# A change to a kernel

A Trainium2 kernel in raw Bass for eight cores. Each change is traced through the code before it is run; then its result is given, and at the end why.

## The reference

~~~python
import jax, jax.numpy as jnp
from jax import lax
import numpy as np
D_MODEL = 1024
BATCH = 8
SEQ = 8192
DEPTH = 1
DEC_BATCH = 16
DEC_SEQ = 32
PAST_LEN = 2048
CHUNK = 64
SGU_CHUNK = 128
N_SGU_HEADS = 4
SGU_WIDTH = D_MODEL // 2
SGU_HEAD_DIM = SGU_WIDTH // N_SGU_HEADS
N_CONV_GROUPS = 4
CONV_WIDTH = D_MODEL // 2
CONV_K = 3
MIX_WIDTH = SGU_WIDTH + CONV_WIDTH
IN_PROJ = 2 * SGU_WIDTH + 3 * CONV_WIDTH
N_MEM = 256
N_MEM_HEADS = 4
MEM_HEAD_DIM = D_MODEL // N_MEM_HEADS
D_FF = -(-8 * D_MODEL // (3 * 256)) * 256
ALPHA = (2.0 * DEPTH) ** 0.25
BETA = (8.0 * DEPTH) ** -0.25
LN_EPS = 1e-5
kernel_name = 'hybrid_sgu_shortconv_memxattn_step'
def _layernorm(x, g, b):
    xf = x.astype(jnp.float32)
    mu = jnp.mean(xf, axis=-1, keepdims=True)
    xc = xf - mu
    var = jnp.mean(jnp.square(xc), axis=-1, keepdims=True)
    return (xc * lax.rsqrt(var + LN_EPS) * g + b).astype(x.dtype)
def _chunk_mask(n):
    idx = jnp.arange(n) // CHUNK
    return idx[None, :] <= idx[:, None]
def _sgu_prompt(u, v, w_s, b_s):
    bsz, s = v.shape[0], v.shape[1]
    n = s // SGU_CHUNK
    w = jnp.where(_chunk_mask(SGU_CHUNK)[None], w_s, 0.0).astype(v.dtype)
    vc = v.reshape(bsz, n, SGU_CHUNK, N_SGU_HEADS, SGU_HEAD_DIM)
    mixed = jnp.einsum('hij,bnjhc->bnihc', w, vc) + b_s.T[None, None, :, :, None]
    return u * mixed.reshape(u.shape)
def _sgu_sample(u, v, w_s, b_s):
    t = v.shape[1]
    w = jnp.where(_chunk_mask(t)[None], w_s[:, :t, :t], 0.0).astype(v.dtype)
    mixed = jnp.einsum('hij,bjhc->bihc', w, v) + b_s[:, :t].T[None, :, :, None]
    return u * mixed
def _layer(x, conv_prev, mem_k, mem_v, sgu_fn,
           w_in, sgu_ln_g, sgu_ln_b, w_s, b_s, w_conv, w_out, ln_mix_g, ln_mix_b,
           w_q, w_mem_o, ln_mem_g, ln_mem_b,
           w_gate, w_up, w_down, ln_ffn_g, ln_ffn_b):
    bsz, s, _ = x.shape
    z = x @ w_in
    u, v, gb, gc, xin = jnp.split(
        z, np.cumsum([SGU_WIDTH, SGU_WIDTH, CONV_WIDTH, CONV_WIDTH]).tolist(), axis=-1)
    u = u.reshape(bsz, s, N_SGU_HEADS, SGU_HEAD_DIM)
    v = _layernorm(v.reshape(bsz, s, N_SGU_HEADS, SGU_HEAD_DIM), sgu_ln_g, sgu_ln_b)
    a_out = sgu_fn(u, v, w_s, b_s).reshape(bsz, s, SGU_WIDTH)
    cx = gc * xin
    cat = jnp.concatenate([conv_prev, cx], axis=1)
    conv = (cat[:, 0:s] * w_conv[0] + cat[:, 1:s + 1] * w_conv[1]
            + cat[:, 2:s + 2] * w_conv[2])
    conv_state = cat[:, -(CONV_K - 1):]
    b_out = gb * conv
    mix = jnp.concatenate([a_out, b_out], axis=-1) @ w_out
    x = _layernorm(ALPHA * x + mix, ln_mix_g, ln_mix_b)
    q = (x @ w_q).reshape(bsz, s, N_MEM_HEADS, MEM_HEAD_DIM)
    sc = jnp.einsum('bshd,bmhd->bhsm', q, mem_k).astype(jnp.float32) * (MEM_HEAD_DIM ** -0.5)
    p = jax.nn.softmax(sc, axis=-1).astype(x.dtype)
    o = jnp.einsum('bhsm,bmhd->bshd', p, mem_v).reshape(bsz, s, D_MODEL)
    x = _layernorm(ALPHA * x + o @ w_mem_o, ln_mem_g, ln_mem_b)
    f = (jax.nn.silu(x @ w_gate) * (x @ w_up)) @ w_down
    x = _layernorm(ALPHA * x + f, ln_ffn_g, ln_ffn_b)
    return x, conv_state, v
def setup_inputs(seed: int = 0) -> dict:
    key = jax.random.key(seed)
    ks = iter(jax.random.split(key, 40))
    nrm = lambda shape, scale: jax.random.normal(next(ks), shape, jnp.float32) * scale
    gain = lambda shape: 1.0 + nrm(shape, 0.01)
    L = DEPTH
    return {
        'x_prompt': nrm((BATCH, SEQ, D_MODEL), 1.0),
        'x_sample': nrm((DEC_BATCH, DEC_SEQ, D_MODEL), 1.0),
        'cache_mem_k': nrm((L, DEC_BATCH, N_MEM, N_MEM_HEADS, MEM_HEAD_DIM), 1.0),
        'cache_mem_v': nrm((L, DEC_BATCH, N_MEM, N_MEM_HEADS, MEM_HEAD_DIM), BETA),
        'state_conv': nrm((L, DEC_BATCH, CONV_K - 1, CONV_WIDTH), 1.0),
        'mem_prompt': nrm((BATCH, N_MEM, D_MODEL), 1.0),
        'w_in': nrm((L, D_MODEL, IN_PROJ), D_MODEL ** -0.5),
        'sgu_ln_g': gain((L, N_SGU_HEADS, SGU_HEAD_DIM)),
        'sgu_ln_b': nrm((L, N_SGU_HEADS, SGU_HEAD_DIM), 0.01),
        'w_s': nrm((L, N_SGU_HEADS, SGU_CHUNK, SGU_CHUNK), SGU_CHUNK ** -0.5),
        'b_s': gain((L, N_SGU_HEADS, SGU_CHUNK)),
        'w_conv': nrm((L, CONV_K, CONV_WIDTH), CONV_K ** -0.5),
        'w_out': nrm((L, MIX_WIDTH, D_MODEL), BETA * MIX_WIDTH ** -0.5),
        'ln_mix_g': gain((L, D_MODEL)),
        'ln_mix_b': nrm((L, D_MODEL), 0.01),
        'w_q': nrm((L, D_MODEL, D_MODEL), D_MODEL ** -0.5),
        'w_mem_k': nrm((L, D_MODEL, D_MODEL), D_MODEL ** -0.5),
        'w_mem_v': nrm((L, D_MODEL, D_MODEL), BETA * D_MODEL ** -0.5),
        'w_mem_o': nrm((L, D_MODEL, D_MODEL), BETA * D_MODEL ** -0.5),
        'ln_mem_g': gain((L, D_MODEL)),
        'ln_mem_b': nrm((L, D_MODEL), 0.01),
        'w_gate': nrm((L, D_MODEL, D_FF), D_MODEL ** -0.5),
        'w_up': nrm((L, D_MODEL, D_FF), D_MODEL ** -0.5),
        'w_down': nrm((L, D_FF, D_MODEL), BETA * D_FF ** -0.5),
        'ln_ffn_g': gain((L, D_MODEL)),
        'ln_ffn_b': nrm((L, D_MODEL), 0.01),
    }
def reference(x_prompt, x_sample, cache_mem_k, cache_mem_v, state_conv, mem_prompt,
              w_in, sgu_ln_g, sgu_ln_b, w_s, b_s, w_conv, w_out, ln_mix_g, ln_mix_b,
              w_q, w_mem_k, w_mem_v, w_mem_o, ln_mem_g, ln_mem_b,
              w_gate, w_up, w_down, ln_ffn_g, ln_ffn_b):
    hp, hs = x_prompt, x_sample
    bp = x_prompt.shape[0]
    mk_p, mv_p, cv_p, cv_s, sv_s = [], [], [], [], []
    for l in range(DEPTH):
        shared = (w_in[l], sgu_ln_g[l], sgu_ln_b[l], w_s[l], b_s[l], w_conv[l], w_out[l],
                  ln_mix_g[l], ln_mix_b[l], w_q[l], w_mem_o[l], ln_mem_g[l], ln_mem_b[l],
                  w_gate[l], w_up[l], w_down[l], ln_ffn_g[l], ln_ffn_b[l])
        mk = (mem_prompt @ w_mem_k[l]).reshape(bp, N_MEM, N_MEM_HEADS, MEM_HEAD_DIM)
        mv = (mem_prompt @ w_mem_v[l]).reshape(bp, N_MEM, N_MEM_HEADS, MEM_HEAD_DIM)
        pad = jnp.zeros((bp, CONV_K - 1, CONV_WIDTH), hp.dtype)
        hp, cp, _ = _layer(hp, pad, mk, mv, _sgu_prompt, *shared)
        hs, cs, vs = _layer(hs, state_conv[l], cache_mem_k[l], cache_mem_v[l], _sgu_sample, *shared)
        mk_p.append(mk); mv_p.append(mv); cv_p.append(cp); cv_s.append(cs); sv_s.append(vs)
    mem_k_prompt = jnp.stack(mk_p)
    mem_v_prompt = jnp.stack(mv_p)
    conv_prompt = jnp.stack(cv_p)
    conv_sample = jnp.stack(cv_s)
    sgu_v_sample = jnp.stack(sv_s)
    return (hp, hs, mem_k_prompt, mem_v_prompt, conv_prompt, conv_sample, sgu_v_sample)
~~~

## The kernel

This version passes the check below. Parts that the changes do not touch are left out, as marked.

~~~python
import contextlib
import numpy as np
import concourse.bass as bass
import concourse.mybir as mybir
from concourse.bass_utils import run_bass_kernel_spmd
F32 = mybir.dt.float32
BF16 = mybir.dt.bfloat16
AF = mybir.ActivationFunctionType
ALU = mybir.AluOpType
D = 1024
DFF = 2816
ALPHA = 2.0 ** 0.25
EPS = 1e-5
NCORES = 8
# ... lines 15 to 32 left out
        self.dma = dma
        self.stream = stream
        self.cnt = 0
class Sched:
# ... lines 37 to 40 left out
    def op(self, eng, fn, reads=(), writes=(), dma=None, extra_deps=()):
# ... lines 42 to 72 left out
    def emit(self, final_wait_eng="sync"):
# ... lines 74 to 98 left out
        with contextlib.ExitStack() as st:
            sems = {e: st.enter_context(nc.semaphore("s_" + e)) for e in COMPUTE}
            dsems = {s: st.enter_context(nc.semaphore("d_" + s)) for s in self.stream_cnt}
            block = st.enter_context(nc.Block())
            for e in QUEUES:
# ... lines 104 to 106 left out
                def body(eng, ops=ops, e=e):
                    waited = {}
                    dwaited = {}
                    for o in ops:
                        best, dmadeps = o.deps
                        for pe_, d in best.items():
                            if waited.get(pe_, 0) < d.sig:
                                eng.wait_ge(sems[pe_], d.sig)
                                waited[pe_] = d.sig
                        for s, c in dmadeps.items():
                            if dwaited.get(s, 0) < c:
# ... lines 118 to 120 left out
                        if o.dma:
# ... lines 122 to 124 left out
                    if e == final_wait_eng:
                        for s, c in self.stream_cnt.items():
                            if dwaited.get(s, 0) < c:
                                eng.wait_ge(dsems[s], c)
# ... lines 129 to 137 stand in the diff
    tab = {"in_v": 4096}
    for m in range(4):
        tab["in_c%d" % m] = 4096
    for nm in ("out", "q", "qT", "mo", "mk", "mv"):
        for h in range(2):
            tab["%s%d" % (nm, h)] = 4096
    for j in range(11):
        tab["gu%d" % j] = 4096
    for h in range(2):
        for p, nk in enumerate((8, 8, 6)):
            tab["d%d%d" % (h, p)] = nk * 512
    return tab
SMP = ("q0", "q1", "sk", "sv", "mo0", "mo1")
def sample_tile(NT):
    return min(6, NT - 2)
# ... lines 153 to 164 stand in the diff
        if t < NT - 1:
            sa += ["in_v"]
        sb += ["gu%d" % j for j in range(11)]
        if t < NT - 1:
            sb += DN
        if t + 1 == ST:
            sb += ["mo0", "mo1"]
    return sa + DN[:4], sb + DN[4:]
def build(NT, debug=False):
    nc = bass.Bass("TRN2", target_bir_lowering=False)
    SEQ = NT * 512
# ... lines 176 to 208 left out
    ST = sample_tile(NT)
    with contextlib.ExitStack() as st:
        def T(name, shape, dt):
            return st.enter_context(nc.sbuf_tensor(name, shape, dt))
        rings = [[T("ringA%d" % i, [128, 4096], BF16) for i in range(NA)], [T("ringB%d" % i, [128, 4096], BF16) for i in range(NB)]]
        xbuf = [T("xbuf%d" % i, [128, 4, D], F32) for i in range(2)]
        F = [T("feat%d" % i, [128, 8, 512], BF16) for i in range(2)]
        F1 = T("F1", [128, 8, 512], BF16)
        hT = T("hT", [128, NKF, 512], BF16)
# ... lines 218 to 220 left out
        lng = [T("lng%d" % i, [128, D], F32) for i in range(3)]
# ... lines 222 to 226 left out
        wT = T("wT", [128, 4, 128], BF16)
# ... lines 228 to 252 left out
        S = Sched(nc)
        op = S.op
        B = {}
        def buf(name, excl=False):
            if name not in B:
                B[name] = Buf(name, excl)
            return B[name]
        b_bank = [buf("bank%d" % i, True) for i in range(8)]
        b_rings = [[buf("ringA%d" % i) for i in range(NA)], [buf("ringB%d" % i) for i in range(NB)]]
        b_hT = [buf("hT%d" % i) for i in range(NKF)]
        b_hTs = [buf("hTs%d" % i) for i in range(NKF)]
        b_F1 = [[buf("F1_%d_%d" % (c, s)) for s in range(4)] for c in range(8)]
        b_F1s = [buf("F1s_%d" % c) for c in range(8)]
        clock = [0]
        zone = [range(8)]
        pairs = [(0, 2, 4, 6)]
# ... lines 269 to 292 left out
            turn["row"] += 1
            return row[i], buf("row%d" % i)
        def mm(out, lhsT, rhs, start, stop, reads, writes):
# ... lines 296 to 301 stand in the diff
            s.x, s.bx = xbuf[t % 2][:, j, :], buf("xb%d_%d" % (t % 2, j))
            cols = slice(j * 128, (j + 1) * 128)
# ... lines 304 to 309 stand in the diff
            s.yst = "yst%d_%d" % (t % 2, j)
            s.sample = False
            return s
        def sample_sub():
            s = Sub()
            s.j, s.SP = 4, 64
            s.x, s.bx = xs_sb[:, :], buf("xs_sb")
# ... lines 317 to 322 stand in the diff
            s.yst = "ysts"
            s.sample = True
            return s
        op("gpsimd", lambda e: e.memset(ident[:], 0.0), writes=[buf("ident")])
        op("gpsimd", lambda e: e.affine_select(out=ident[:], in_=ident[:], compare_op=ALU.not_equal, fill=1.0,
                                                base=0, pattern=[[-1, 128]], channel_multiplier=1),
# ... lines 329 to 336 stand in the diff
        op("scalar", lambda e: e.dma_start(out=wst[:, 0:512], in_=wsT), writes=[b_wst], dma="c_ws")
        op("scalar", lambda e: e.dma_start(out=ws2[32:64, 0:512], in_=wsT[0:32, :]), writes=[b_ws2], dma="c_w2")
        op("scalar", lambda e: e.dma_start(out=cs_sb[:].rearrange("p a b -> p (a b)"), in_=cst), writes=[buf("cs_sb")], dma="c_cs")
        op("scalar", lambda e: e.dma_start(out=bsb[:].rearrange("p a b -> p (a b)"), in_=b_s[0:1, :].to_broadcast([128, 512])),
           writes=[buf("bsb")], dma="c_bs")
        def load_ln(i):
            op("scalar", lambda e: e.dma_start(out=lng[i][:], in_=ln_g[i][0:1, :].to_broadcast([128, D])),
               writes=[buf("lng%d" % i)], dma="c_lg%d" % i)
            op("scalar", lambda e: e.dma_start(out=lnb[i][:], in_=ln_b[i][0:1, :].to_broadcast([128, D])),
               writes=[buf("lnb%d" % i)], dma="c_lb%d" % i)
        def load_sample():
            op("scalar", lambda e: e.dma_start(out=xs_sb[:], in_=xs), writes=[buf("xs_sb")], dma="c_xs")
            op("gpsimd", lambda e: e.dma_start(out=FXs[:].rearrange("p a b -> p (a b)"), in_=xsT), writes=[buf("FXs")], dma="xsT")
        wst3 = wst[:, 0:512].rearrange("p (h i) -> p h i", h=4)
        op("vector", lambda e: e.tensor_copy(out=wT[:], in_=wst3), reads=[b_wst], writes=[buf("wT")])
# ... lines 352 to 358 left out
        def gating_bias():
# ... lines 360 to 363 left out
            for h in range(4):
                op("vector", lambda e, h=h: e.scalar_tensor_tensor(out=bss[:, h, :], in0=bk2[:, h * 32:(h + 1) * 32], scalar=cs_sb[:, h, 8:9],
                                                                   in1=bsb[:, h, 0:32], op0=ALU.mult, op1=ALU.add),
                   reads=[bb2, buf("cs_sb"), buf("bsb")], writes=[buf("bss")])
            for h in range(4):
                op("vector", lambda e, h=h: e.scalar_tensor_tensor(out=bsb[:, h, :], in0=bk[:, h * 128:(h + 1) * 128], scalar=cs_sb[:, h, 8:9],
                                                                   in1=bsb[:, h, :], op0=ALU.mult, op1=ALU.add),
# ... lines 371 to 375 left out
        def cast_ahead(n):
            if n in frow:
                r = frow[n]
                op("gpsimd", lambda e: e.dma_start(out=fsc[r], in_=skd if n == "sk" else svd), writes=[buf("fsc%d" % r)], dma="y_" + n)
            else:
# ... lines 381 to 386 stand in the diff
            while loaded[q] <= min(upto, len(seqs[q]) - 1):
# ... lines 388 to 393 stand in the diff
                    r = frow[n]
                    op("sync", lambda e, tile=tile, r=r: e.dma_start(out=tile[:], in_=fsc[r]),
                       reads=[buf("fsc%d" % r)], writes=[bt], dma="r" + sn)
                    continue
                r, nv = prow[n], tab[n]
                uses = sum(x.count(n) for x in seqs)
                times[n] = times.get(n, 0) + 1
                first = min(TURN.get(n, 1), uses)
                if times[n] <= first and n not in early:
                    op("gpsimd", lambda e, tile=tile, r=r, nv=nv: e.dma_start(out=tile[:, 0:nv], in_=wpk[r, :, 0:nv]),
                       writes=[bt], dma="p" + sn)
                    if times[n] == first and uses > first and n[:2] != "mo":
                        back[q, i] = lambda tile=tile, r=r, nv=nv, bt=bt, sn=sn: op(
                            "sync", lambda e: e.dma_start(out=wsc[r, :, 0:nv], in_=tile[:, 0:nv]),
                            reads=[bt], writes=[buf("wsc%d" % r)], dma="w" + sn)
                    continue
                op("sync", lambda e, tile=tile, r=r, nv=nv: e.dma_start(out=tile[:, 0:nv], in_=wsc[r, :, 0:nv]),
                   reads=[buf("wsc%d" % r)], writes=[bt], dma="r" + sn)
        def use_piece(name, q=0, ahead=None):
            i = used[q]
            assert seqs[q][i] == name, (i, seqs[q][i], name)
            used[q] += 1
            if (q, i) in back:
                back.pop((q, i))()
# ... lines 418 to 427 stand in the diff
               writes=[buf("F%d_%d" % (i, j)) for j in range(4)], dma="xT%d" % i)
        def resid_half(s, bk, bb, half, li):
            sl = slice(half * 512, (half + 1) * 512)
            SP, j = s.SP, s.j
            bS = buf("st2_%d_%d" % (li, j))
            op("vector", lambda e: e.scalar_tensor_tensor(out=s.x[0:SP, sl], in0=s.x[0:SP, sl], scalar=ALPHA, in1=bk[0:SP, :],
                                                          op0=ALU.mult, op1=ALU.add), reads=[bb, s.bx], writes=[s.bx])
            op("vector", lambda e: e.bn_stats(out=st2[0:SP, li, j, half * 6:(half + 1) * 6], in_=s.x[0:SP, sl]),
               reads=[s.bx], writes=[bS])
        def ln_rstd(s, li):
            SP, j = s.SP, s.j
            bS, bM, bV, bR = [buf("%s_%d_%d" % (n, li, j)) for n in ("st2", "mv2", "ve2", "rs2")]
# ... lines 440 to 450 left out
        def ln_shift(s, li):
            SP, j = s.SP, s.j
            bR = buf("rs2_%d_%d" % (li, j))
# ... lines 454 to 472 left out
        def x_to_feat(s):
            to_feat(s.row, s.brow, s.SP, s.F0, [s.bF0])
        def proj_resid(s, pcs, src, b_src, li):
            SP = s.SP
            for half in range(2):
                rg, brg = pcs[half]
                brg = brg if isinstance(brg, list) else [brg]
                bk, bb = take()
                order = (0, 4, 1, 5, 2, 6, 7, 3) if li == 0 else range(8)
                for n, kc in enumerate(order):
                    mm(bk[0:SP, :], src[:, kc, :], rg[:, kc * 512:(kc + 1) * 512], n == 0, n == 7, [b_src[kc]] + brg, [bb])
                resid_half(s, bk, bb, half, li)
                give(bb)
            ln_full(s, li)
        def in_v(s, pc):
            rg, brg = pc
            SP, j = s.SP, s.j
            bk, bb = take()
            for kc in range(8):
                mm(bk[0:SP, :], s.FX[:, kc, :], rg[:, kc * 512:(kc + 1) * 512], kc == 0, kc == 7, [s.bFX, brg], [bb])
            s.vbank = bk, bb
        def v_stats(s):
            SP, j = s.SP, s.j
            bk, bb = s.vbank
            bS, bM, bV, bR, bN = [buf("%s_%d" % (n, j)) for n in ("st6", "mv4", "ve4", "rs4", "nm4")]
            for h in range(4):
                op("vector", lambda e, h=h: e.bn_stats(out=st6[0:SP, j, h, :], in_=bk[0:SP, h * 128:(h + 1) * 128]), reads=[bb], writes=[bS])
            for h in range(4):
                op("vector", lambda e, h=h: e.bn_aggr(out=mv4[0:SP, j, h, :], in_=st6[0:SP, j, h, :]), reads=[bS], writes=[bM])
            op("vector", lambda e: e.tensor_scalar(out=ve4[0:SP, j, :], in0=mv4[0:SP, j, :, 1], scalar1=EPS, scalar2=None, op0=ALU.add),
               reads=[bM], writes=[bV])
            op("gpsimd", lambda e: e.tensor_tensor(out=rs4[0:SP, j, :], in0=ve4[0:SP, j, :], in1=mhalf[0:SP, :], op=ALU.pow),
               reads=[bV, buf("mhalf")], writes=[bR])
        def v_norm(s):
            SP, j = s.SP, s.j
            bk, bb = s.vbank
            bM, bR, bN = [buf("%s_%d" % (n, j)) for n in ("mv4", "rs4", "nm4")]
            if not s.sample:
# ... lines 511 to 519 stand in the diff
            op("sync", lambda e: e.dma_start(out=g_[0:64, 0:512], in_=sgu_g[0:1, :].to_broadcast([64, 512])), writes=[bg], dma="c_g")
            op("sync", lambda e: e.dma_start(out=b_[0:64, 0:512], in_=sgu_b[0:1, :].to_broadcast([64, 512])), writes=[bb_], dma="c_b")
            for h in range(4):
                hs = slice(h * 128, (h + 1) * 128)
                op("vector", lambda e, h=h, hs=hs: e.tensor_scalar(out=n_[0:64, hs], in0=bk[0:64, hs], scalar1=mv4[0:64, j, h, 0:1],
                                                                   scalar2=rs4[0:64, j, h:h + 1], op0=ALU.subtract, op1=ALU.mult),
                   reads=[bb, bM, bR], writes=[bn])
            give(bb)
            op("scalar", lambda e: e.activation(out=v_ln_s[:], in_=n_[0:64, 0:512], func=AF.Copy), reads=[bn], writes=[buf("v_lns")])
            op("vector", lambda e: e.tensor_tensor(out=g_[0:64, 0:512], in0=n_[0:64, 0:512], in1=g_[0:64, 0:512], op=ALU.mult),
               reads=[bn, bg], writes=[bg])
            op("vector", lambda e: e.tensor_tensor(out=b_[0:64, 0:512], in0=g_[0:64, 0:512], in1=b_[0:64, 0:512], op=ALU.add),
               reads=[bg, bb_], writes=[bb_])
            op("sync", lambda e: e.dma_start(out=sv_o, in_=b_[0:64, 0:512]), reads=[bb_], dma="o_sv")
# ... lines 534 to 543 stand in the diff
            sg, bsg = take_scr()
            cx, bcx = take_scr()
            acc, bac = take_scr()
            us, bus = take_scr()
            op("vector", lambda e: e.scalar_tensor_tensor(out=sg[:, 0:512].rearrange("p (s i) -> p s i", s=4), in0=b0.rearrange("p (s i) -> p s i", s=4),
                                                          scalar=cs_sb[:, m, 7:8], in1=bsb[:, m:m + 1, :].to_broadcast([128, 4, 128]),
                                                          op0=ALU.mult, op1=ALU.add),
               reads=[bb0, buf("bsb"), buf("cs_sb")], writes=[bsg])
            for g in range(4):
                bk, bb = take()
                bks.append((bk, bb))
                for kc in range(8):
                    w = rg[:, kc * 512 + g * 128:kc * 512 + (g + 1) * 128]
                    mm(bk[:, :], w, FX[:, kc, :], kc == 0, kc == 7, bFX + [brg], [bb])
                    if smp:
                        mm(bs_[:, g * 64:(g + 1) * 64], w, FXs[:, kc, :], kc == 0, kc == 7, [buf("FXs"), brg], [bbs])
                if g == 0:
                    op("scalar", lambda e, bk=bk: e.activation(out=cx[:, 2:514], in_=bk, func=AF.Copy), reads=[bb], writes=[bcx])
            (bgc, bbgc), (bgb, bbgb), (bu, bbu) = bks[1:]
            op("scalar", lambda e: e.activation(out=us[:, 0:512], in_=bu, func=AF.Copy), reads=[bbu], writes=[bus])
            op("vector", lambda e: e.tensor_copy(out=cx[:, 0:2], in_=halo_p[:, m, :]), reads=[buf("halo_p")], writes=[bcx])
            op("vector", lambda e: e.tensor_tensor(out=cx[:, 2:514], in0=bgc, in1=cx[:, 2:514], op=ALU.mult),
               reads=[bbgc, bcx], writes=[bcx])
            op("vector", lambda e: e.tensor_scalar(out=acc[:, 0:512], in0=cx[:, 0:512], scalar1=cs_sb[:, m, 4:5], scalar2=None, op0=ALU.mult),
               reads=[bcx, buf("cs_sb")], writes=[bac])
            for q in (1, 2):
                op("vector", lambda e, q=q: e.scalar_tensor_tensor(out=acc[:, 0:512], in0=cx[:, q:q + 512], scalar=cs_sb[:, m, 4 + q:5 + q],
# ... lines 571 to 580 stand in the diff
            (s1, b1), (s2, b2), (s3, b3), (s4, b4) = [take_scr() for q in range(4)]
            xi_, us_, ac_, sg_ = s2[:, 0:64], s4[:, 0:64], s3[:, 0:64], s1[:, 0:64]
            op("scalar", lambda e: e.activation(out=xi_, in_=bs_[:, 0:64], func=AF.Copy), reads=[bbs], writes=[b2])
            op("scalar", lambda e: e.activation(out=us_, in_=bs_[:, 192:256], func=AF.Copy), reads=[bbs], writes=[b4])
# ... lines 585 to 588 left out
            op("vector", lambda e: e.tensor_tensor(out=cxs[:, :, 2:34], in0=v3(bs_[:, 64:128]), in1=v3(xi_), op=ALU.mult),
               reads=[bbs, b2], writes=[bcs])
            op("vector", lambda e: e.tensor_scalar(out=v3(ac_), in0=cxs[:, :, 0:32], scalar1=cs_sb[:, m, 4:5], scalar2=None, op0=ALU.mult),
# ... lines 592 to 608 left out
        def softmax_rows(s, pair, bb2, r0, r1):
            j = s.j
            bN, bD, bR = buf("nmx%d" % j), buf("den%d" % j), buf("rdn%d" % j)
# ... lines 612 to 623 left out
        def scores(s, pcs):
            pair, got = take(True)
            for (bk, bbk), (rg, brg) in zip(got, pcs):
                brg = brg if isinstance(brg, list) else [brg]
                for kc in range(8):
                    mm(bk[:, :], s.F0[:, kc, :], rg[:, kc * 512:(kc + 1) * 512], kc == 0, kc == 7, [s.bF0] + brg, [bbk])
            s.row, s.brow = take_row()
            bb2 = [b for a, b in got]
            softmax_rows(s, pair, bb2, 0, 128)
            give(*bb2)
        def p_to_feat(s):
            to_feat(s.row, s.brow, s.SP, s.F1, s.bF1)
        def sample_q(s):
            for n in range(2):
                rg, brg = use_piece("q%d" % n)
# ... lines 639 to 646 left out
        def sample_softmax(s):
            rg, brg = use_piece("sk", 0, 1)
# ... lines 649 to 660 left out
        def sample_o(s):
            rg, brg = use_piece("sv")
# ... lines 663 to 676 left out
        def gate_up(t, f, pc, smp):
            rg, brg = pc
# ... lines 679 to 693 left out
            sg, bsg = take_scr()
# ... lines 695 to 697 left out
            if smp:
                s1, b1 = take_scr()
# ... lines 700 to 721 left out
        def down_half(subs, half):
            was, zone[0] = zone[0], range(4)
            bks = [take() for s in subs[:4]]
            zone[0] = (7,)
            bks += [take() for s in subs[4:]]
            zone[0] = was
            def lazy():
                for p in range(3):
                    yield use_piece("d%d%d" % (half, p), 1)
            gen = down_mms(subs, bks, lazy())
            def d(n):
                for _ in range(n):
                    if next(gen) == NKF:
                        for s, (bk, bb) in zip(subs, bks):
                            down_resid(s, bk, bb, half)
                        if half == 0:
                            for s in subs:
                                down_stats(s, 0)
            return d
        def ln3_steps(s):
# ... lines 742 to 745 left out
            def c():
                ln_shift(s, 2)
                op("sync", lambda e: e.dma_start(out=s.y, in_=s.x[0:SP]), reads=[s.bx], dma=s.yst)
            return [a, lambda: ln_scale(s, 2), c]
        def skew(lists):
            out = []
            n = max([len(x) + i for i, x in enumerate(lists)] or [0])
            for k in range(n):
                for i, x in enumerate(lists):
                    if 0 <= k - i < len(x):
                        out.append(x[k - i])
            return out
        KT = hT[:, 0:4, :].rearrange("p a b -> p (a b)").rearrange("p (c m) -> p c m", c=8)
# ... lines 759 to 767 stand in the diff
                    m = q * 2 + i
                    for kc in range(8):
                        mm(bk[:, i * 256:(i + 1) * 256], rg[:, kc * 512 + m * 128:kc * 512 + (m + 1) * 128], memb[:, kc, :],
                           kc == 0, kc == 7, b_mem + [brg], [bb])
                c = n * 4 + q * 2
                sg, bsg = take_scr()
                op("scalar", lambda e, bk=bk, sg=sg: e.activation(out=sg[:, 0:512], in_=bk, func=AF.Copy), reads=[bb], writes=[bsg])
                op("vector", lambda e, bk=bk, c=c: e.tensor_copy(out=KT[:, c:c + 2, :], in_=bk.rearrange("p (c m) -> p c m", c=2)),
                   reads=[bb], writes=bKT)
                give(bb)
                op("sync", lambda e, sg=sg, c=c: e.dma_start(
# ... lines 779 to 785 stand in the diff
                for hh in range(2):
                    for dc in range(2):
                        o = (hh * 2 + dc) * 1024 + dm * 128
                        mm(bk[:, hh * 256:(hh + 1) * 256], rg[:, o:o + 128], KT[:, n * 4 + hh * 2 + dc, :], dc == 0, dc == 1,
                           bKT + [brg], [bb])
                op("scalar", lambda e, bk=bk, dm=dm: e.activation(out=dst[:, dm * 512:(dm + 1) * 512], in_=bk, func=AF.Copy, scale=1.0 / 16.0),
# ... lines 792 to 799 stand in the diff
                bk, bb = take()
                for dc in range(2):
                    kc = h * 2 + dc
                    mm(bk[:, :], KT[:, kc, mc * 128:(mc + 1) * 128], rg[:, kc * 512:(kc + 1) * 512], dc == 0, dc == 1,
                       bKT + [brg], [bb])
                op("scalar" if i % 2 else "vector",
                   (lambda e, bk=bk, i=i: e.activation(out=dst[:, i * 512:(i + 1) * 512], in_=bk, func=AF.Copy)) if i % 2 else
                   (lambda e, bk=bk, i=i: e.tensor_copy(out=dst[:, i * 512:(i + 1) * 512], in_=bk)),
# ... lines 808 to 869 stand in the diff
            if 1 < t < NT:
                steps += [lambda j=j: load_x(t, j) for j in range(4)]
            nf = [0]
# ... lines 873 to 876 left out
            def f(n=1, quiet=False):
                for _ in range(n):
                    if nf[0] == NKF:
                        return
                    if nf[0] % 2 == 0:
                        pcf[0] = use_piece("gu%d" % (nf[0] // 2), 1)
                    gate_up(t - 1, nf[0], pcf[0], smp_f)
                    nf[0] += 1
                    if not quiet:
                        step()
            if t == NT:
                x_to_feat(prev[2])
                x_to_feat(prev[3])
                f(NKF)
                while steps:
                    step()
                pcs = [use_piece(n, 0, 3) for n in DN[:4]] + [use_piece(n, 1) for n in DN[4:]]
                for s in prev:
                    for half in range(2):
                        bk, bb = take()
                        for k in down_mms([s], [(bk, bb)], pcs[half * 3:half * 3 + 3]):
                            pass
                        down_resid(s, bk, bb, half)
                        if half == 0:
                            down_stats(s, 0)
# ... lines 902 to 907 stand in the diff
            x_to_feat(prev[2])
            in_v(subs[0], pc)
            x_to_feat(prev[3])
            in_v(subs[1], pc)
            if smp_f:
                x_to_feat(prev[4])
            v_stats(subs[0])
            v_stats(subs[1])
            v_norm(subs[0])
            f(1, True)
            in_v(subs[2], pc)
            v_norm(subs[1])
            v_stats(subs[2])
            in_v(subs[3], pc)
# ... lines 922 to 938 left out
            if t == NT - 1:
                op("sync", lambda e: e.dma_start(out=cvp_o, in_=halo_p[:].rearrange("p a b -> p (a b)")), reads=[buf("halo_p")], dma="o_cp")
            if smp:
                op("sync", lambda e: e.dma_start(out=cvs_o, in_=halo_s[:].rearrange("p a b -> p (a b)")), reads=[buf("halo_s")], dma="o_cs")
            pc = [use_piece("out0"), use_piece("out1")]
            for j in range(4):
                proj_resid(subs[j], pc, subs[j].F1, subs[j].bF1, 0)
                f(2)
                if j:
                    x_to_feat(subs[j - 1])
            if smp:
                proj_resid(ss, pc, ss.F1, ss.bF1, 0)
# ... lines 951 to 958 stand in the diff
            scores(subs[0], pc)
            x_to_feat(subs[3])
            if smp:
                x_to_feat(ss)
            d(5)
            scores(subs[1], pc)
            d(6)
            p_to_feat(subs[0])
            scores(subs[2], pc)
            d(5)
            p_to_feat(subs[1])
            scores(subs[3], pc)
# ... lines 971 to 976 left out
            pc = [use_piece("vw0"), use_piece("vw1")]
# ... lines 978 to 998 left out
            done, prev = prev, subs + ([ss] if smp else [])
# ... lines 1000 to 1004 left out
    if NT not in _CACHE:
# ... lines 1006 to 1065 left out
def run(inputs, NT):
# ... lines 1067 to 1069 left out
    R = res.results
    y_prompt = np.stack([R[c]["y_prompt"] for c in range(NCORES)]).reshape(NCORES, NT * 512, D)
    y_sample = np.concatenate([R[c]["y_sample"].reshape(2, 32, D) for c in range(NCORES)], axis=0)
    mk = np.stack([R[c]["mem_k_prompt"].reshape(D, 256).T.reshape(256, 4, 256) for c in range(NCORES)])[None]
    mv = np.stack([R[c]["mem_v_prompt"].reshape(D, 256).T.reshape(256, 4, 256) for c in range(NCORES)])[None]
    cvp = np.stack([R[c]["conv_prompt"].reshape(128, 4, 2).transpose(2, 1, 0).reshape(2, 512) for c in range(NCORES)])[None]
    cvs = np.concatenate([R[c]["conv_sample"].reshape(128, 4, 4).transpose(2, 1, 0).reshape(2, 2, 512) for c in range(NCORES)], axis=0)[None]
    sv = np.concatenate([R[c]["sgu_v_sample"].reshape(2, 32, 4, 128) for c in range(NCORES)], axis=0)[None]
# ... lines 1078 to 1081 left out
~~~

## The check

Each version is built for the chip and then run in the instruction-level simulator with its race detector on. The run must end, and the outputs must be finite and agree with the reference within bounds. A version can fail by a data race, a semaphore race, a deadlock, NaN or inf, wrong values, a read of memory that it has not written, or a refusal by the build. The simulator fills memory that was never written with NaN and refuses most reads of bytes that still belong to an earlier tile.

## Change 1, to the kernel above

~~~diff
--- before.py
+++ after.py
@@ -129,9 +129,7 @@
                 getattr(block, e)(body)
 NKF = 22
 NA, NB = 4, 3
-TURN = {"in_v": 2, "out0": 2, "out1": 2}
-TURN.update({"in_c%d" % m: 2 for m in range(4)})
-TURN.update({"gu%d" % j: 2 for j in range(11)})
+TURN = {"gu%d" % j: 1 if j < 5 else 2 for j in range(11)}
 TURN.update({"d%d%d" % (h, p): 3 for h in range(2) for p in range(3)})
 DN = ["d%d%d" % (h, p) for h in range(2) for p in range(3)]
 def piece_table():
@@ -153,12 +151,13 @@
 def piece_plan(NT):
     ST = sample_tile(NT)
     sa = ["in_v"]
-    sb = []
+    sb = ["mk0", "mk1", "qT0", "qT1", "mv0", "mv1"]
     for t in range(NT):
-        sa += ["in_c%d" % m for m in range(4)] + ["out0", "out1"]
-        if t == 0:
-            sa += ["mk0", "mk1", "qT0", "qT1", "mv0", "mv1", "mo0", "mo1", "in_v"]
-            sb += ["gu%d" % j for j in range(11)] + (DN if NT > 1 else [])
+        if t != 1:
+            sa += ["in_c%d" % m for m in range(4)] + ["out0", "out1"]
+        if t < 2:
+            sa += ["in_v"] if t else ["mo0", "mo1", "fv0", "fv1"]
+            sb += ["gu%d" % j for j in range(11)] + DN + (["mo0", "mo1"] if t + 1 == ST else [])
             continue
         sa += ["qk0", "qk1"]
         sa += ["q0", "q1", "vw0", "vw1", "sk", "sv"] if t == ST else ["vw0", "vw1"]
@@ -296,6 +295,10 @@
             op("tensor", lambda e: e.matmul(out, lhsT=lhsT, rhs=rhs, start=start, stop=stop), reads=reads, writes=writes)
         class Sub:
             pass
+        def mixer(t):
+            if t == 1:
+                return hT[:, 12:20, :], [[b_hT[12 + c]] * 4 for c in range(8)]
+            return F1, b_F1
         def main_sub(t, j):
             s = Sub()
             s.j, s.SP = j, 128
@@ -304,6 +307,9 @@
             s.FX = s.F0 = F[t % 2][:, :, cols]
             s.bFX = s.bF0 = buf("F%d_%d" % (t % 2, j))
             s.F1, s.bF1 = F1[:, :, cols], [b_F1[c][j] for c in range(8)]
+            mix, bmix = mixer(t)
+            s.mix, s.bmix = mix[:, :, cols], [bmix[c][j] for c in range(8)]
+            s.v = [(mix[:, 4 + h, cols], bmix[4 + h][j]) for h in range(4)]
             s.hT, s.bhT = hT[:, :, cols], b_hT
             s.y = yp[t * 512 + j * 128:t * 512 + (j + 1) * 128, :]
             s.P, s.bP = Pf[j % 2][:, :], [buf("Pf%d" % (j % 2))]
@@ -317,6 +323,7 @@
             s.FX, s.bFX = FXs[:, :, :], buf("FXs")
             s.F0, s.bF0 = F0s[:, :, :], buf("F0s")
             s.F1, s.bF1 = F1s[:, :, :], b_F1s
+            s.mix, s.bmix = s.F1, s.bF1
             s.hT, s.bhT = hTs[:, :, :], b_hTs
             s.y = ys
             s.P, s.bP = Pf[0][0:64, :], [buf("Pf0")]
@@ -329,8 +336,8 @@
            reads=[buf("ident")], writes=[buf("ident")])
         op("gpsimd", lambda e: e.memset(mhalf[:], -0.5), writes=[buf("mhalf")])
         op("gpsimd", lambda e: e.memset(halo_p[:], 0.0), writes=[buf("halo_p")])
-        memb = rings[1][2][:, 0:2048].rearrange("p (k m) -> p k m", k=8)
-        b_mem = [b_rings[1][2]]
+        memb = lng[2][:].bitcast(BF16).rearrange("p (k m) -> p k m", k=8)
+        b_mem = [buf("lng2")]
         op("gpsimd", lambda e: e.memset(ones[:], 1.0), writes=[buf("ones")])
         wst, b_wst = take_scr()
         ws2, b_ws2 = take_scr()
@@ -381,6 +388,9 @@
                 r = prow[n]
                 early.add(n)
                 op("gpsimd", lambda e: e.dma_start(out=wsc[r], in_=wpk[r]), writes=[buf("wsc%d" % r)], dma="y_" + n)
+        def cast_ahead_for(t):
+            for n in {ST - 3: ("q0", "q1", "sk"), ST - 2: ("sv", "mo0", "mo1")}.get(t, ()) if ST > 3 else {ST - 1: SMP}.get(t, ()):
+                cast_ahead(n)
         loaded = [0, 0]
         used = [0, 0]
         def emit_ring_loads(q, upto):
@@ -388,6 +398,8 @@
                 i = loaded[q]
                 loaded[q] += 1
                 n = seqs[q][i]
+                if n[:2] == "fv":
+                    continue
                 slot = i % (NA, NB)[q]
                 tile, bt, sn = rings[q][slot], b_rings[q][slot], "%s%d" % ("ab"[q], slot)
                 if n in frow:
@@ -418,10 +430,10 @@
             emit_ring_loads(q, i + ((NA, NB)[q] - 2 + q if ahead is None else ahead))
             slot = i % (NA, NB)[q]
             return rings[q][slot], b_rings[q][slot]
-        def load_x(t, j):
+        def load_x(t, j, after=()):
             i = t % 2
             op("sync", lambda e: e.dma_start(out=xbuf[i][:, j, :], in_=xp[t * 512 + j * 128:t * 512 + (j + 1) * 128, :]),
-               writes=[buf("xb%d_%d" % (i, j))] + ([buf("vwst%d" % (j // 2))] if t == 1 else []), dma="x%d_%d" % (i, j))
+               writes=[buf("xb%d_%d" % (i, j))], dma="x%d_%d" % (i, j), extra_deps=after)
         def load_xT(t):
             i = t % 2
             op("gpsimd", lambda e: e.dma_start(out=F[i][:].rearrange("p a b -> p (a b)"), in_=xT[t]),
@@ -511,9 +523,9 @@
                 op("vector", lambda e: e.scalar_tensor_tensor(out=nm4[:, j, :], in0=mv4[:, j, :, 0], scalar=-1.0, in1=rs4[:, j, :],
                                                               op0=ALU.mult, op1=ALU.mult), reads=[bM, bR], writes=[bN])
                 for h in range(4):
-                    op("scalar", lambda e, h=h: e.activation(out=F1[:, 4 + h, j * 128:(j + 1) * 128], in_=bk[:, h * 128:(h + 1) * 128],
+                    op("scalar", lambda e, h=h: e.activation(out=s.v[h][0], in_=bk[:, h * 128:(h + 1) * 128],
                                                              func=AF.Identity, scale=rs4[:, j, h:h + 1], bias=nm4[:, j, h:h + 1]),
-                       reads=[bb, bR, bN], writes=[b_F1[4 + h][j]])
+                       reads=[bb, bR, bN], writes=[s.v[h][1]])
                 give(bb)
                 return
             (n_, bn), (g_, bg), (b_, bb_) = take_scr(), take_scr(), take_scr()
@@ -534,10 +546,11 @@
         def in_c(t, m, pc, smp):
             rg, brg = pc
             FX, bFX = F[t % 2], [buf("F%d_%d" % (t % 2, j)) for j in range(4)]
+            mix, bmix = mixer(t)
             b0, bb0 = take()
             for j in range(4):
-                mm(b0[:, j * 128:(j + 1) * 128], F1[:, 4 + m, j * 128:(j + 1) * 128], wT[:, m, :], True, True,
-                   [b_F1[4 + m][j], buf("wT")], [bb0])
+                mm(b0[:, j * 128:(j + 1) * 128], mix[:, 4 + m, j * 128:(j + 1) * 128], wT[:, m, :], True, True,
+                   [bmix[4 + m][j], buf("wT")], [bb0])
             bks = []
             if smp:
                 bs_, bbs = take()
@@ -571,10 +584,10 @@
                                                                    in1=acc[:, 0:512], op0=ALU.mult, op1=ALU.add),
                    reads=[bcx, bac, buf("cs_sb")], writes=[bac])
             op("vector", lambda e: e.tensor_copy(out=halo_p[:, m, :], in_=cx[:, 512:514]), reads=[bcx], writes=[buf("halo_p")])
-            op("vector", lambda e: e.tensor_tensor(out=F1[:, 4 + m, :], in0=bgb, in1=acc[:, 0:512], op=ALU.mult),
-               reads=[bbgb, bac], writes=b_F1[4 + m])
-            op("vector", lambda e: e.tensor_tensor(out=F1[:, m, :], in0=sg[:, 0:512], in1=us[:, 0:512], op=ALU.mult),
-               reads=[bsg, bus], writes=b_F1[m])
+            op("vector", lambda e: e.tensor_tensor(out=mix[:, 4 + m, :], in0=bgb, in1=acc[:, 0:512], op=ALU.mult),
+               reads=[bbgb, bac], writes=bmix[4 + m])
+            op("vector", lambda e: e.tensor_tensor(out=mix[:, m, :], in0=sg[:, 0:512], in1=us[:, 0:512], op=ALU.mult),
+               reads=[bsg, bus], writes=bmix[m])
             give(bb0, *[bb for bk, bb in bks])
             if not smp:
                 return
@@ -759,9 +772,9 @@
         bKT = b_hT[0:4]
         flat = lambda a: a.rearrange("p a b -> p (a b)")
         qk_st = [(flat(hT[:, 4 + 8 * n:12 + 8 * n, :]), b_hT[4 + 8 * n:12 + 8 * n]) for n in range(2)]
-        vw_st = [(flat(xbuf[1][:, 2 * n:2 * n + 2, :]).bitcast(BF16), [buf("vwst%d" % n)]) for n in range(2)]
+        vw_st = []
         def mem_proj(pn, dsto, n):
-            rg, brg = use_piece("%s%d" % (pn, n))
+            rg, brg = use_piece("%s%d" % (pn, n), 1)
             for q in range(2):
                 bk, bb = take()
                 for i in range(2):
@@ -779,7 +792,7 @@
                     out=dsto[c * 128:(c + 2) * 128, :].rearrange("(c p) m -> p c m", p=128), in_=sg[:, 0:512].rearrange("p (c m) -> p c m", c=2)),
                    reads=[bsg], dma="o_kv_" + bsg.name)
         def fold_q(n):
-            rg, brg = use_piece("qT%d" % n)
+            rg, brg = use_piece("qT%d" % n, 1)
             dst, bd = qk_st[n]
             for dm in range(8):
                 bk, bb = take()
@@ -792,8 +805,8 @@
                    reads=[bb], writes=[bd[dm]])
                 give(bb)
             op("sync", lambda e: e.dma_start(out=fsc[n], in_=dst), reads=bd, writes=[buf("fsc%d" % n)], dma="fs%d" % n)
-        def fold_o(n):
-            rg, brg = use_piece("mo%d" % n)
+        def fold_o(n, pc):
+            rg, brg = pc
             dst, bd = vw_st[n]
             for i in range(8):
                 h, mc = i // 2, i % 2
@@ -808,62 +821,88 @@
                    reads=[bb], writes=bd)
                 give(bb)
             op("sync", lambda e: e.dma_start(out=fsc[2 + n], in_=dst), reads=bd, writes=[buf("fsc%d" % (2 + n))], dma="fs%d" % (2 + n))
+        def last_mm():
+            return [S.q["tensor"][-1]]
         load_xT(0)
-        emit_ring_loads(0, 2)
+        emit_ring_loads(0, 0)
+        load_xT(1)
+        emit_ring_loads(0, 3)
         op("gpsimd", lambda e: e.dma_start(out=memb, in_=memT.rearrange("p (k m) -> p k m", k=8)), writes=b_mem, dma="mem")
+        emit_ring_loads(1, 1)
         gating_bias()
-        pc = use_piece("in_v")
-        for j in range(4):
-            vs = [main_sub(0, j)] if j == 0 else vs + [main_sub(0, j)]
-            in_v(vs[j], pc)
-            v_stats(vs[j])
-            if j:
-                v_norm(vs[j - 1])
-        v_norm(vs[3])
+        s0, s1 = [[main_sub(t, j) for j in range(4)] for t in range(2)]
+        pc = use_piece("in_v", 0, 3)
+        both = s0 + s1
+        for i, s in enumerate(both):
+            in_v(s, pc)
+            v_stats(s)
+            if i:
+                v_norm(both[i - 1])
+        v_norm(both[7])
+        load_ln(0)
         for m in range(4):
-            in_c(0, m, use_piece("in_c%d" % m), False)
-            if m == 0:
-                load_ln(0)
-                for j in range(4):
-                    load_x(0, j)
-        pc = [use_piece("out0"), use_piece("out1")]
-        subs = [main_sub(0, j) for j in range(4)]
-        for j in range(4):
-            proj_resid(subs[j], pc, subs[j].F1, subs[j].bF1, 0)
-            if j > 1:
-                x_to_feat(subs[j - 2])
+            pc = use_piece("in_c%d" % m, 0, 3)
+            for t in range(2):
+                in_c(t, m, pc, False)
+                if m == t:
+                    for j in range(4):
+                        load_x(t, j, last_mm())
+        emit_ring_loads(1, 2)
+        pc = [use_piece("out0", 0, 3), use_piece("out1", 0, 3)]
+        def out(s):
+            proj_resid(s, pc, s.mix, s.bmix, 0)
+        out(s0[0])
+        out(s0[1])
+        out(s0[2])
+        x_to_feat(s0[0])
+        out(s0[3])
+        x_to_feat(s0[1])
         mem_proj("mk", mk_o, 0)
-        x_to_feat(subs[2])
+        x_to_feat(s0[2])
+        out(s1[0])
+        x_to_feat(s0[3])
         mem_proj("mk", mk_o, 1)
-        x_to_feat(subs[3])
+        out(s1[1])
         load_ln(1)
         fold_q(0)
+        x_to_feat(s1[0])
+        out(s1[2])
+        x_to_feat(s1[1])
+        out(s1[3])
+        x_to_feat(s1[2])
         fold_q(1)
         zone[0] = range(4, 8)
-        scores(subs[0], qk_st)
-        scores(subs[1], qk_st)
+        scores(s0[0], qk_st)
+        x_to_feat(s1[3])
+        scores(s0[1], qk_st)
         mem_proj("mv", mv_o, 0)
-        p_to_feat(subs[0])
-        scores(subs[2], qk_st)
-        p_to_feat(subs[1])
+        p_to_feat(s0[0])
+        scores(s0[2], qk_st)
+        p_to_feat(s0[1])
         mem_proj("mv", mv_o, 1)
-        scores(subs[3], qk_st)
-        p_to_feat(subs[2])
-        zone[0] = range(8)
-        fold_o(0)
-        p_to_feat(subs[3])
-        fold_o(1)
-        load_xT(1)
-        emit_ring_loads(1, 1)
+        scores(s0[3], qk_st)
+        p_to_feat(s0[2])
+        pc = [use_piece("mo%d" % n, 0, 1) for n in range(2)]
+        for n in range(2):
+            tile, bt = use_piece("fv%d" % n, 0, 0)
+            vw_st.append((tile[:, :], [bt]))
+        fold_o(0, pc[0])
+        p_to_feat(s0[3])
+        fold_o(1, pc[1])
+        emit_ring_loads(0, used[0] + 1)
+        pairs[0] = (0, 2)
         for j in range(4):
-            proj_resid(subs[j], vw_st, subs[j].F1, subs[j].bF1, 1)
-            if j > 1:
-                x_to_feat(subs[j - 2])
+            proj_resid(s0[j], vw_st, s0[j].F1, s0[j].bF1, 1)
+            if j:
+                p_to_feat(s1[j - 1])
+            scores(s1[j], qk_st)
+            if j:
+                x_to_feat(s0[j - 1])
+        p_to_feat(s1[3])
         load_ln(2)
-        for j in range(4):
-            load_x(1, j)
         load_sample()
-        prev, done = subs, []
+        zone[0], pairs[0] = range(8), (0, 2, 4, 6)
+        prev, done = s0, []
         for t in range(1, NT + 1):
             smp, smp_f = t == ST, t == ST + 1
             steps = skew([ln3_steps(s) for s in done])
@@ -902,6 +941,21 @@
                     for g in ln3_steps(s):
                         g()
                 break
+            if t == 1:
+                x_to_feat(prev[3])
+                f(4)
+                for j in range(4):
+                    proj_resid(s1[j], vw_st, s1[j].F1, s1[j].bF1, 1)
+                    f(3)
+                    if j in (1, 2):
+                        x_to_feat(s1[j - 1])
+                f(NKF)
+                load_xT(2)
+                cast_ahead_for(t)
+                for half in range(2):
+                    down_half(prev, half)(NKF)
+                done, prev = prev, s1
+                continue
             subs = [main_sub(t, j) for j in range(4)]
             ss = sample_sub() if smp else None
             pc = use_piece("in_v")
@@ -951,8 +1005,7 @@
             f(NKF)
             if t < NT - 1:
                 load_xT(t + 1)
-            for n in {ST - 3: ("q0", "q1", "sk"), ST - 2: ("sv", "mo0", "mo1")}.get(t, ()) if ST > 3 else {ST - 1: SMP}.get(t, ()):
-                cast_ahead(n)
+            cast_ahead_for(t)
             d = down_half(prev, 0)
             zone[0], pairs[0] = (6,) if smp_f else (6, 7), (4,)
             pc = [use_piece("qk0"), use_piece("qk1")]
~~~

### Trace

1. The hunks in order.
   - `TURN` keeps gu (1 or 2) and d (3); other pieces fall to 1.
   - `piece_plan` moves mk/qT/mv to ring B, merges tiles 0 and 1 into one in_c/out pass, and adds `fv0`, `fv1`.
   - `mixer(1)` puts tile 1's mix in `hT[:, 12:20, :]`. `s.mix`, `s.bmix` and `s.v` are new names.
   - `memb` moves to `lng[2]`.
   - `cast_ahead_for` is factored out, and `fv` is never loaded.
   - `load_x` gains `extra_deps` and loses `vwst`.
   - `v_norm` and `in_c` write through mix.
   - `vw_st` becomes ring A tiles.
   - The prologue interleaves tiles 0 and 1, and t == 1 gets its own branch.

2. Ring A, four slots. Indices are in_v 0, in_c0..3 1-4, out0 5, out1 6, mo0 7, mo1 8, fv0 9, fv1 10, in_v 11, in_c0 12, in_c1 13. Does `ahead` 3 overwrite a live piece? Using in_c0 (i=1) loads index 4 into slot 0, whose in_v matmuls for all eight subs are already emitted. Using out0 (5) loads 8 into slot 0, where in_c3 is done. Using out1 (6) reaches 9, which is `fv` and does `continue` after advancing `loaded`. Out tiles sit in slots 1 and 2, mo tiles in 3 and 0. No live tile is hit.

3. fv0 is 9 % 4 = slot 1 and fv1 is slot 2. All eight `out(...)` calls precede `fold_o`, and its writes name `[bt]`, so they follow the out matmuls and the write-back reads. `emit_ring_loads(0, used[0] + 1)` has used 11, so it loads 11 and 12 into slots 3 and 0, after both folds. Slot 1 is next loaded by `use_piece("in_v")` at t=2 (upto 13). Does anything read `vw_st` after that? Its last readers are the `proj_resid(s1[j], vw_st, ...)` calls at t=1, where every `use_piece` is on ring 1. Closed.

4. Ring B, three slots: mk0 0, mk1 1, qT0 2, qT1 3, mv0 4, mv1 5, gu0 6. Default ahead is 3 - 2 + 1 = 2, so using i loads i+2 into the slot of i-1. Each of `mem_proj` and `fold_q` finishes its piece first, and the call order mk0, mk1, qT0, qT1, mv0, mv1 satisfies the name assert. At t=1, f consumes gu0..10 and both halves consume DN, as planned.

5. Write-backs with `first` = 1. in_v is cast at index 0; `back.pop` emits the wsc write at its use, and index 11 reads wsc with `reads=[buf("wsc%d")]`. gu0..4 behave likewise, 17 pieces apart. mo keeps no write-back, and its later load relies on `cast_ahead_for`, called at t=1 and in later trips. For the full 16 tiles ST is 6, with casts at t=3 and t=4; for four tiles ST is 2, with the cast at t=1. Both are covered.

6. `hT` regions: KT is 0-3, qk_st is 4-11 and 12-19, tile 1's mix is 12-19. Does fold_q(1) overwrite a live mix? It follows `out(s1[3])`, the last mix reader. fold_q(0) touches only 4-11. Gate_up of tile 0 writes hT after `scores(s1[3])` and `fold_o`, with the same `b_hT` buffers tracked.

7. `writes=bmix[4 + m]` names one buffer four times for tile 1. Would the op depend on itself? Lines 42-72, which form the dependencies, are left out; no printed line shows a self-edge, so this is only a residual risk. The existence of `S.q` and the form of `extra_deps` are hidden too.

8. `memb` over `lng[2]`: 1024 fp32 is 4096 bytes, or 2048 bf16, viewed as 8 by 256. The buffer name "lng2" equals the one in `load_ln`. `load_ln(2)` is emitted after mv1, so the DMA waits for the last matmul read. Nothing reads lng2 as gains earlier.

9. F1: `p_to_feat(s1[j-1])` writes column j-1 after `proj_resid(s0[j-1])` read it. F[1] columns are overwritten by `x_to_feat(s1[..])` only after both in_c passes. `load_xT(2)` writes F[0] after `f(NKF)`, the last reader. x_to_feat coverage: s0[0..2] in the loop, s0[3] at t=1; s1[0], s1[1] at t=1; s1[2], s1[3] at the head of t=2. Each occurs once.

10. The halo is right: m outer and t inner passes `halo_p[:, m, :]` from tile 0 to 1. `mv4_j` and its kin are reused by s1[0] only after `v_norm` of s0[0]. xbuf[1] now holds x from m == 1 onward and nothing stages there. At t=2 `done` is s0, so stores and reloads of xbuf[0] keep their order through `s.bx`.

11. Rows rotate by `take_row`. If `ln_full` takes one, then in the last prologue loop s0[0]'s row is followed by takes for s1[0], s0[1] and s1[1] before `x_to_feat(s0[0])`, a span of four. The old loop visibly spanned three. The number of rows is in left-out lines, so this neither fails nor closes. With three rows it would give wrong values.

12. Banks: zone 4-7 serves single takes while `pairs[0] = (0, 2)` gives scores banks 0-3. `down_half` at t=1 takes 0-3 and gives them after each half. Both variables are restored before the loop.

13. Deadlock: `last_mm()` returns an already emitted tensor op, so that wait points backwards in emission order, as do the ring waits. A sync queue stall ends once that matmul completes. Slot streams stay serial: the second `wa1` write reads a tile loaded only after the first write's read finished.

14. No printed line gives a fault. The riskiest new access is the fold output in ring slots 1 and 2, closed by `if n[:2] == "fv": continue` and the bounded `emit_ring_loads(0, used[0] + 1)`. The row count remains the main doubt, with wrong values as its outcome. The forecast is a pass.

Verdict before the run: it passes the check (chance of passing: 77 in 100).

### Result

The version passed the check. It also gave the right result on a Trainium2 chip.

## Why change 1 passed

A near version gave wrong values:

~~~text
output 0 (8, 8192, 1024): relative error 6.495e-02 (under 2e-2 is asked for); farthest at (0, 6422, 921): 1.7412399053573608 for 2.3282690048217773
output 1 (16, 32, 1024): relative error 2.314e-03 (under 2e-2 is asked for); farthest at (10, 18, 802): 1.192930817604065 for 1.1803706884384155
output 2 (1, 8, 256, 4, 256): relative error 2.348e-03 (under 2e-2 is asked for); farthest at (0, 3, 254, 2, 6): 0.6281509399414062 for 0.6158917546272278
output 3 (1, 8, 256, 4, 256): relative error 2.348e-03 (under 2e-2 is asked for); farthest at (0, 3, 72, 1, 79): -1.4556676149368286 for -1.448356032371521
[cut]
~~~

From that version to this one:

~~~diff
--- before.py
+++ after.py
@@ -137,5 +137,5 @@
     for m in range(4):
         tab["in_c%d" % m] = 4096
-    for nm in ("out", "q", "qT", "mo", "mk", "mv", "fv"):
+    for nm in ("out", "q", "qT", "mo", "mk", "mv"):
         for h in range(2):
             tab["%s%d" % (nm, h)] = 4096
@@ -158,5 +158,5 @@
         if t < 2:
             sa += ["in_v"] if t else ["mo0", "mo1", "fv0", "fv1"]
-            sb += ["gu%d" % j for j in range(11)] + DN
+            sb += ["gu%d" % j for j in range(11)] + DN + (["mo0", "mo1"] if t + 1 == ST else [])
             continue
         sa += ["qk0", "qk1"]
@@ -399,8 +399,8 @@
                 loaded[q] += 1
                 n = seqs[q][i]
+                if n[:2] == "fv":
+                    continue
                 slot = i % (NA, NB)[q]
                 tile, bt, sn = rings[q][slot], b_rings[q][slot], "%s%d" % ("ab"[q], slot)
-                if n[:2] == "fv":
-                    continue
                 if n in frow:
                     r = frow[n]
@@ -883,11 +883,12 @@
         scores(s0[3], qk_st)
         p_to_feat(s0[2])
-        pc = [use_piece("mo%d" % n) for n in range(2)]
+        pc = [use_piece("mo%d" % n, 0, 1) for n in range(2)]
         for n in range(2):
-            tile, bt = use_piece("fv%d" % n)
+            tile, bt = use_piece("fv%d" % n, 0, 0)
             vw_st.append((tile[:, :], [bt]))
         fold_o(0, pc[0])
         p_to_feat(s0[3])
         fold_o(1, pc[1])
+        emit_ring_loads(0, used[0] + 1)
         pairs[0] = (0, 2)
         for j in range(4):
~~~

The risky place is the fold of `mo0` and `mo1`. In ring A these pieces have indices 7 and 8, so they sit in slots 3 and 0. `fv0` and `fv1`, at indices 9 and 10, only claim slots 1 and 2 as output space. Next come `in_v` (11, slot 3) and `in_c0` (12, slot 0). The code's rule is that `use_piece` emits loads up to `i + ahead`, and a tile must be read in emission order before its slot is loaded again.

Here `use_piece("mo%d" % n, 0, 1)` reaches 8 and 9, and `use_piece("fv%d" % n, 0, 0)` reaches 9 and 10. Nothing refills slots 3 and 0 until `emit_ring_loads(0, used[0] + 1)`, after both folds.

The near version used the default, `NA - 2` = 2. `fv0` then emitted load 11 over `mo0`, and `fv1` emitted load 12 over `mo1`, before `fold_o`. The folds multiplied by finite but wrong weights, in an order the dependencies likely kept free of races. The results went to `fsc` rows 2 and 3 too, which fits output 0 failing at 6.495e-02 with its farthest point at row 6422, far past the first two tiles. The printed outputs 1, 2 and 3 are within bounds. The removed `"fv"` table entry and the moved `continue` likely change nothing here, and the added sample `mo` pieces matter only when `ST` is at most 2.

The trace in hindsight. The forecast was right. Steps 2 and 3 decided it: they place `mo` in slots 3 and 0 and the refill "after both folds". Step 3 never worked out the look-ahead arguments 1 and 0, of which the 0 on `fv0` and `fv1` is what keeps loads 11 and 12 back; step 14 credits the `continue` and the later call instead, so the closure is partial.

Step 9, "Each occurs once", is false for `x_to_feat` as a whole: each sub of tiles 0 and 1 gets it twice, after `out` and after the `vw_st` projection. Its list covers only the second set.

Step 7 (repeated buffers, `S.q`) and step 11 (row count, a span of four) rested on left-out lines; the pass settles both doubts for this version.

To carry over. When ring slots are borrowed as output space, list which piece each default look-ahead would load, and check that every source tile is read, in emission order, before its slot is refilled.
